# A change to a kernel

A Trainium2 kernel in raw Bass. Each change is traced through the code before it is run; then its result is given, and at the end why.

## The inputs

From the reference program:

~~~python
D_MODEL = 1024
BATCH = 1
SEQ = 256
DEPTH = 2
N_EVEN = (DEPTH + 1) // 2
N_ODD = DEPTH // 2
N_SUB = 3
RMS_EPS = 1e-6
FFN_RES = 0.5
D_FF = ((8 * D_MODEL // 3 + 127) // 128) * 128
POOL_WINDOWS = (2, 4, 8, 16)
POOL_GROUPS = len(POOL_WINDOWS)
POOL_DIM = D_MODEL // 2
POOL_GROUP_DIM = POOL_DIM // POOL_GROUPS
D_SSM = D_MODEL
SSD_HEADDIM = 64
SSD_HEADS = D_SSM // SSD_HEADDIM
SSD_GROUPS = 2
D_STATE = 128
CONV_K = 4
CONV_DIM = D_SSM + 2 * SSD_GROUPS * D_STATE
SSD_CHUNK = 128
IN_AB = POOL_DIM + D_SSM + CONV_DIM + SSD_HEADS
OUT_AB = POOL_DIM + D_SSM
MLA_HEADS = 16
QK_NOPE = 64
QK_ROPE = 32
V_DIM = 64
Q_LORA = 768
KV_LORA = 256
IN_MLA = Q_LORA + KV_LORA + QK_ROPE
ROPE_THETA = 10000.0
Q_BLOCK = 128
DEPTH_2 = 1
MEM_LEN = 256
HEAD_DIM = 64
N_HEADS = D_MODEL // HEAD_DIM
N_KV_GROUPS = 4
HEADS_PER_GROUP = N_HEADS // N_KV_GROUPS
CMP_BLOCK = 32
CMP_STRIDE = 16
SEL_BLOCK = 64
SEL_TOP_N = 16
WINDOW = 512
SEL_Q_CHUNK = 16
CONV_CH = D_MODEL
CONV_WIDTH = 31
def setup_inputs(seed=0):
    out = dict(first_inputs(seed))
    for name, value in second_inputs(seed + 1).items():
        if name != "x":
            out[name + "_2"] = value
    return out
def setup_inputs(seed=0):
    import zlib
    import numpy as np
    out = dict(_drawn_inputs(seed))
    spreads = {}
    factors = {'pool_scale': 6.117,
     'ssd_conv_b': 7.591,
     'ssd_d': 8.0,
     'ssd_norm_g': 4.305,
     'mla_q_norm_g': 8.0,
     'mla_kv_norm_g': 8.0,
     'norm_mix_g_2': 6.385,
     'conv_dw_b_2': 11.392,
     'conv_ln_g_2': 23.351,
     'conv_ln_b_2': 21.917,
     'cmp_pos_2': 3.568,
     'norm_x_g_2': 168.146,
     'norm_ffn_g_2': 11.502,
     'final_norm_g_2': 22.836}
    for name, (base, spread) in spreads.items():
        noise = np.random.default_rng([zlib.crc32(name.encode()), seed]).standard_normal(out[name].shape)
        drawn = base * np.exp(spread * noise) if base else spread * noise
        out[name] = __import__('jax').numpy.asarray(drawn.astype(out[name].dtype))
    for name, factor in factors.items():
        out[name] = (out[name] * factor).astype(out[name].dtype)
    return out
~~~

## The kernel

This version passes the check below. Parts that the changes do not touch are left out, as marked.

~~~python
from contextlib import ExitStack
import math
import numpy as np
import concourse.bass as bass
from concourse import mybir
F32 = mybir.dt.float32
F32R = mybir.dt.float32r
I32 = mybir.dt.int32
ALU = mybir.AluOpType
ACT = mybir.ActivationFunctionType
AX = mybir.AxisListType.X
P = 128
D = 1024
L = 256
QT = L // P
KT = D // P
FF = 2816
FT = FF // P
FG = FT // 2
# ... lines 20 to 25 left out
HEADS = 16
N_CMP = (L - 32) // 16 + 1
COLS = [("c", 8), ("mod_b", 144), ("norm_g", 48), ("pool_scale", 4), ("conv_w", 48), ("conv_b", 12),
        ("q_norm", 6), ("kv_norm", 2), ("ssd_norm", 8), ("mix", 8), ("dw_w", 248), ("dw_b", 8),
        ("ln_g", 8), ("ln_b", 8), ("nx", 8), ("nffn", 8)]
SMALL = [("pool_w", 512), ("w1", 2048), ("w2", 128),
# ... lines 32 to 35 left out
    at, out = 0, {}
# ... lines 37 to 40 left out
COL, NCOL = offsets(COLS)
SML, NSML = offsets(SMALL)
CST, NCST = offsets(CONST)
# ... lines 44 to 49 left out
def build(nc, a):
    n_stream = N_BLOCKS
    ctx = ExitStack()
    with ctx:
# ... lines 54 to 60 left out
            def up(self, by=1):
                self.n += by
                return by
# ... lines 64 to 73 left out
        cols = sb("cols", [P, NCOL])
        small = sb("small", [P, NSML])
        cst = sb("cst", [P, NCST])
# ... lines 77 to 79 left out
        cact = sb("cact", [P, KT])
        biasc = sb("biasc", [P, QT, 16, HEADS])
        st = sb("st", [P, 64])
        same_lane = sb("same_lane", [P, 4, 32])
        mod_lanes, mod_sum = sb("mod_lanes", [P, 16]), sb("mod_sum", [P, 4])
        rowv = sb("rowv", [P, 48])
        posi = sb("posi", [P, QT], I32)
# ... lines 87 to 90 left out
        ps = [ctx.enter_context(nc.psum_tensor(f"ps{i}", [P, 512], F32)) for i in range(8)]
        gate_dram = nc.dram_tensor("gate_scratch", [6, D], F32, kind="Internal").ap()
        u_dram = nc.dram_tensor("u_scratch", [HEADS, P, 384], F32, kind="Internal").ap()
        def col(name, i=0, n=1):
            return cols[:, COL[name][0] + i:COL[name][0] + i + n]
        def cs(name, lo=0, hi=None, rows=P):
            s, e = CST[name]
            return cst[0:rows, s + lo:(e if hi is None else s + hi)]
# ... lines 99 to 110 left out
        ident = cs("ident")
        V, A, T, G = Count("vector_steps"), Count("scalar_steps"), Count("tensor_steps"), Count("pool_steps")
        landed = [sem(f"block_landed{i}") for i in range(RING)]
        pair_bias = [sem(f"pair_bias_landed{i}") for i in range(3)]
        hi_done, lo_done, used = sem("block_hi_done"), sem("block_lo_done"), sem("block_used")
        mod_landed = [[sem(f"mod_landed{pair}{half}") for half in range(2)] for pair in range(3)]
        mod_step = sem("mod_product_added")
# ... lines 118 to 122 left out
        mod_cols, mod_added = sem("mod_columns"), sem("mod_added")
        mod_swapped, mod_summed, mod_gathered = sem("mod_blocks_swapped"), sem("mod_lanes_summed"), sem("mod_lanes_gathered")
        mod_taken = sem("mod_sum_taken")
# ... lines 126 to 131 stand in the diff
        def split_hi(act, h):
            s = h % RING
            act.wait_ge(landed[s], 16 * (h // RING + 1))
# ... lines 135 to 137 left out
        def split_lo(dve, h):
# ... lines 139 to 150 left out
            def _(act):
                split_hi(act, h)
# ... lines 153 to 156 left out
                def _(dve):
                    split_lo(dve, h)
# ... lines 159 to 161 left out
        def pay_lo():
            while lo_owed:
                h = lo_owed.pop(0)
                @block.vector
                def _(dve):
                    split_lo(dve, h)
        def pay_splits():
            pay_lo()
            while owed[0]:
                owed[0] -= 1
# ... lines 172 to 180 stand in the diff
                    for s in range(RING):
                        sp.wait_ge(lo_done, i * RING + (s - RING + 1))
                        sp.dma_start(raw[:, s, :], a["stream"][bass.ds(i * RING + s, 1), :, :]
                                     .rearrange("a p n -> p (a n)")).then_inc(landed[s], 16)
            def one(h):
                sp.wait_ge(lo_done, h - RING + 1)
                by_tile = BY_TILE <= h < BY_TILE + 24 or Z_BY_TILE <= h < Z_BY_TILE + 8 or LATENT <= h < LATENT + 8
                if by_tile:
                    base = BY_TILE if h >= BY_TILE else LATENT if h >= LATENT else Z_BY_TILE
                    first, tile = h - (h - base) % 8, (h - base) % 8
# ... lines 191 to 195 left out
                else:
# ... lines 197 to 201 left out
                    sp.dma_start(raw[:, h % RING, :], a["stream"][block_at, :, :]).then_inc(landed[h % RING], 16)
# ... lines 203 to 215 left out
            for h in range(n_stream // RING * RING, n_stream):
                one(h)
# ... lines 218 to 257 stand in the diff
                          .rearrange("p (t n) -> p t n", t=4)).then_inc(mod_landed[pair][half], 16)
        def mod_landings(c):
            if isinstance(c, int) and c < PRE:
                return 16 * (c // 3 + 1)
            return c * 16 - 16 * (PRE - 2)
        def mod_products(dve, c, ks, turns=PRE, first=False):
            for k in ks:
                half, t = k // 4, k % 4
                w = mraw[mod_pair(c)][half][:, t, :]
                if t == 0:
                    dve.wait_ge(mod_landed[mod_pair(c)][half], mod_landings(c))
                total = modp_first[c] if first else modp
                if k == 0:
                    if not first:
                        dve.wait_ge(mod_cols, turns)
                        if not isinstance(c, int) or c > turns:
# ... lines 274 to 284 stand in the diff
            for j in range(4):
# ... lines 286 to 294 stand in the diff
                dve.wait_ge(mod_gathered, n)
            VE.tensor_reduce(mod_lanes[:, :], mod_swap.rearrange("p (b r) -> p b r", r=32), AX, ALU.add).then_inc(mod_summed, 1)
        def mod_gather(pe, c, turns):
# ... lines 298 to 300 left out
            TE.matmul(ps[7][:, 0:16], same_lane[:, :, :].rearrange("p a b -> p (a b)"), mod_lanes[:, :],
                      start=True, stop=True).then_inc(mod_gathered, 1)
        def mod_take(act, c, turns):
# ... lines 304 to 307 left out
            for g in range(4):
                rows = slice(32 * g, 32 * g + 32)
                last = E.activation(mod_sum[rows, :], ps[7][rows, g:16:4], ACT.Copy)
            last.then_inc(mod_taken, 1)
        def mod_place(pool, c, turns):
# ... lines 313 to 315 left out
            bl = slice(COL["mod_b"][0] + c * 4, COL["mod_b"][0] + c * 4 + 4) if isinstance(c, int) \
                else bass.ds(c * 4 + COL["mod_b"][0], 4)
            GE.tensor_tensor(modc[:, sl], mod_sum[:, :], cols[:, bl], ALU.add).then_inc(mod_added, 1)
        def mod_add(dve, c, turns, place=0):
            dve.wait_ge(mod_cols, turns + 1)
            sl = slice(c * 4, c * 4 + 4) if isinstance(c, int) else bass.ds(c * 4, 4)
            bl = slice(COL["mod_b"][0] + c * 4, COL["mod_b"][0] + c * 4 + 4) if isinstance(c, int) \
                else bass.ds(c * 4 + COL["mod_b"][0], 4)
            sums = ps[7][:, place:place + 256].rearrange("p (a b) -> p a b", b=64)[:, :, 0]
            VE.tensor_tensor(modc[:, sl], sums, cols[:, bl], ALU.add).then_inc(mod_added, 1)
        @block.scalar
        def _(act):
# ... lines 328 to 361 stand in the diff
                @block.scalar
                def _(act):
                    act.wait_ge(A.sem, A.n)
                    if landed_first is not None:
                        act.wait_ge(landed_first.sem, landed_first.n)
                    for f, fs in enumerate(halves):
                        act.wait_ge(V.sem, src_ready[q, f])
                        E.activation(dst(q)[:, fs], src(q)[:, fs], ACT.Square, scale=1.0 / 32,
                                       accum_out=st[:, 2 * q + f:2 * q + f + 1]).then_inc(A.sem, A.up())
                @block.gpsimd
                def _(pool):
                    pool.wait_ge(A.sem, A.n)
                    GE.tensor_scalar(st[:, 8 + q:9 + q], st[:, 2 * q:2 * q + 1], st[:, 2 * q + 1:2 * q + 2], EPS,
                                       ALU.add, ALU.add).then_inc(G.sem, G.up())
                    pool.wait_ge(G.sem, G.n)
                    GE.tensor_tensor(st[:, 16 + q:17 + q], st[:, 8 + q:9 + q], st[:, 60:61], ALU.pow).then_inc(G.sem, G.up())
                pooled[q] = G.n
# ... lines 379 to 390 stand in the diff
                        VE.tensor_scalar(dst(q)[:, fs], src(q)[:, fs], st[:, 16 + q:17 + q], None, ALU.mult).then_inc(V.sem, V.up())
# ... lines 392 to 433 stand in the diff
        def squares(src, ready, late_mod=None):
            pooled, rooted, diag_at = {}, {}, {}
            start = A.n
            def square(q, f):
                fs = slice(f * 512, (f + 1) * 512)
                @block.scalar
                def _(act):
# ... lines 441 to 443 left out
                    E.activation(junk[:, 2 * q + f, :], src(q)[:, fs], ACT.Square, scale=1.0 / 32,
                                   accum_out=st[:, 2 * q + f:2 * q + f + 1]).then_inc(A.sem, A.up())
                pooled[q] = A.n
            def root(q):
                @block.gpsimd
                def _(pool):
# ... lines 450 to 453 left out
                    GE.tensor_tensor(st[:, 16 + q:17 + q], st[:, 8 + q:9 + q], st[:, 60:61], ALU.pow).then_inc(G.sem, G.up())
# ... lines 455 to 460 left out
            def _(act):
                act.wait_ge(G.sem, rooted[0])
                E.activation(rstd_diag[:, 0, :], ident, ACT.Copy, scale=st[:, 16:17]).then_inc(A.sem, A.up())
# ... lines 464 to 466 left out
            if late_mod is not None:
                @block.vector
                def _(dve):
                    mod_products(dve, late_mod, (6, 7), turns_at[late_mod])
            @block.vector
            def _(dve):
                dve.wait_ge(G.sem, rooted[1])
                VE.tensor_scalar(rstd_diag[:, 1, :], ident, st[:, 17:18], None, ALU.mult).then_inc(V.sem, V.up())
            diag_at[1] = (V.n, A.n)
            return diag_at
        x_ready = {}
        kt_ready = {}
# ... lines 479 to 485 stand in the diff
            if by_tokens:
                added = dict(src_ready)
                diag_at = squares(src, src_ready, late_mod)
                if after_squares is not None:
                    after_squares()
                    kept_before = A.n
            elif segs and segs[0] == (0, D):
                src = dst
            elif segs:
# ... lines 495 to 512 left out
                def _(pool):
                    pool.wait_ge(V.sem, V.n)
                    GE.tensor_tensor(st[:, 16:16 + 2 * n], st[:, 8:8 + 2 * n],
                                       st[:, 60:61].to_broadcast([P, 2 * n]), ALU.pow).then_inc(G.sem, G.up())
                @block.vector
                def _(dve):
                    dve.wait_ge(G.sem, G.n)
                    for q in range(QT):
                        for s, (b, e) in enumerate(segs):
                            i = q * n + s
                            VE.tensor_scalar(dst(q)[:, b:e], src(q)[:, b:e], st[:, 16 + i:17 + i], None, ALU.mult).then_inc(V.sem, V.up())
                        for f in range(2):
                            src_ready[q, f] = V.n
                src = dst
# ... lines 527 to 538 left out
            in_bank_of = (4, 5, 0, 1, 6, 7, 2, 3) if early == 4 else (2, 4, 0, 1, 6, 7, 5, 3)
            def transpose_tile(kt, qs):
                @block.tensor
# ... lines 542 to 547 stand in the diff
                    if late_mod is not None and kt == 5 and qs[0] == 1:
                        pe.wait_ge(mod_added, late_mod + 1)
                    if mods_before and kt == (5 if by_tokens else 3) and qs[0] == 0:
                        pe.wait_ge(mod_added, mods_before)
# ... lines 552 to 559 left out
                    for q in qs:
# ... lines 561 to 563 left out
                        else:
                            pe.wait_ge(V.sem, src_ready[q, kt // 4])
# ... lines 566 to 619 left out
                def _(dve):
                    dve.wait_ge(A.sem, hi_step[kt])
                    VE.tensor_tensor(lo2, src2, hi2.bitcast(F32), ALU.subtract).then_inc(V.sem, V.up())
# ... lines 623 to 628 left out
                    def _(pe):
                        pe.wait_ge(V.sem, added[QT - 1, 1])
                        mod_turn(pe, late_mod, place=L)
                    @block.vector
                    def _(dve):
                        mod_add(dve, late_mod, turns_at[late_mod], place=L)
# ... lines 635 to 649 left out
        def split_T(src, kt, n):
            @block.scalar
            def _(act):
# ... lines 653 to 655 left out
                E.activation(t_hi[:, kt:kt + n, :].rearrange("p a b -> p (a b)"), src, ACT.Copy).then_inc(A.sem, A.up())
            @block.vector
            def _(dve):
                dve.wait_ge(A.sem, A.n)
                VE.tensor_tensor(t_lo[:, kt:kt + n, :].rearrange("p a b -> p (a b)"), src,
                                   t_hi[:, kt:kt + n, :].rearrange("p a b -> p (a b)").bitcast(F32), ALU.subtract).then_inc(V.sem, V.up())
# ... lines 662 to 664 left out
        def gate_row(kind):
# ... lines 666 to 669 left out
            def _(pool):
                pool.wait_ge(mod_added, min(N_MOD, kind[0] // 4 + 2))
                pool.wait_ge(V.sem, V.n)
                GE.tensor_scalar(gcol[:, :], modc[:, kind[0]:kind[0] + 8], float(kind[1]), None, ALU.mult).then_inc(G.sem, G.up())
# ... lines 674 to 676 left out
                pool.dma_start(grow[:, :], line.to_broadcast([P, D])).then_inc(row_landed, 16)
# ... lines 678 to 848 left out
        def ffn(call, n_mod, mod0, residual, next_mod=None):
# ... lines 850 to 854 left out
            late_mod = n_mod == FG
# ... lines 856 to 1108 left out
        def add_residual(kind):
            for q in range(QT):
                for f in range(2):
                    @block.vector
                    def _(dve):
# ... lines 1114 to 1121 left out
                        if kind is not None:
# ... lines 1123 to 1126 left out
                            dve.wait_ge(V.sem, V.n)
                            VE.tensor_tensor(x[:, q, fs], x[:, q, fs], product[:, f, :], ALU.add).then_inc(V.sem, V.up())
                        else:
# ... lines 1130 to 1136 stand in the diff
                def gain_and_scale():
                    @block.vector
                    def _(dve):
# ... lines 1140 to 1142 left out
                        dve.wait_ge(mod_added, (max(sh, sc) + 8) // 4)
                        VE.scalar_tensor_tensor(out=sg[:, :], in0=modc[:, sc:sc + 8], scalar=1.0, in1=gain(0, 8),
                                                  op0=ALU.add, op1=ALU.mult).then_inc(V.sem, V.up())
# ... lines 1146 to 1152 stand in the diff
        def mod_at(layer, which):
# ... lines 1154 to 1160 stand in the diff
        xb = ar(0, 12, 259)
        xc = ar(3108, 12, L)
        up = ar(6180, 4, 272)
        zT = ar(7268, KT, L)
        xdt, xde = ar(9316, QT, D), ar(0, D)
# ... lines 1166 to 1169 left out
        state = ar(14984, D)
        btok = ar(16008, 2, P)
        dcol = ar(16264, KT)
        narrow_product(16, ps[2], ahead=4)
        narrow_at, dt_read = A.n, [0]
        @block.gpsimd
        def _(pool):
            pool.wait_ge(T.sem, T.n)
            pool.wait_ge(used, blocks["pe"])
            GE.memset(xb[:, :, 0:3], 0.0).then_inc(G.sem, G.up())
            GE.memset(up[:, :, 0:16], 0.0).then_inc(G.sem, G.up())
        gate_row((mod_at(0, 5), 1.0))
        def step_sizes():
            at = T.n
            @block.vector
            def _(dve):
                dve.wait_ge(T.sem, at)
                for q in range(QT):
                    VE.tensor_tensor(dtr[:, q, :], ps[7][:, q * 16:(q + 1) * 16], rowv[:, 0:16], ALU.add).then_inc(V.sem, V.up())
                dt_read[0] = V.n
                for odd in range(2):
                    part = slice(64 * odd, 64 * odd + 64)
                    VE.tensor_copy(dcol[part, :], rowv[part, 32 + odd:48:2]).then_inc(V.sem, V.up())
# ... lines 1193 to 1198 left out
            def _(act):
                act.wait_ge(V.sem, V.n)
                E.activation(dte, dtu, ACT.Exp).then_inc(A.sem, A.up())
                E.activation(alog, rowv[:, 16:32], ACT.Exp).then_inc(A.sem, A.up())
            @block.vector
            def _(dve):
                dve.wait_ge(A.sem, A.n)
                VE.tensor_scalar(dtu, dte, 1.0, None, ALU.add).then_inc(V.sem, V.up())
            @block.scalar
            def _(act):
                act.wait_ge(V.sem, V.n)
                E.activation(dtv, dtu, ACT.Ln).then_inc(A.sem, A.up())
            @block.vector
            def _(dve):
# ... lines 1213 to 1224 left out
                VE.tensor_tensor(adt, dtr, alog.unsqueeze(1).to_broadcast([P, QT, 16]), ALU.mult).then_inc(V.sem, V.up())
        copied, tapped, smooth_at, turned_up, by_step, gone = {}, {}, {}, {}, {}, {}
        small_at = {}
        def xbc_copy(pair, bank):
            dst = xb[:, 2 * pair:2 * pair + 2, 3:259] if pair < 6 else up[:, 2 * pair - 12:2 * pair - 10, 16:272]
            v_at, done = V.n, blocks["pe"]
            @block.scalar
            def _(act):
# ... lines 1233 to 1237 left out
                E.activation(dst, bank[:, :].rearrange("p (a b) -> p a b", b=L), ACT.Copy).then_inc(A.sem, A.up())
# ... lines 1239 to 1242 left out
            def _(act):
                act.wait_ge(A.sem, copied[pair])
                for tl in (2 * pair, 2 * pair + 1):
                    E.activation(xc[:, tl, :], xb[:, tl, 0:L], ACT.Identity, scale=col("conv_w", tl),
                                 bias=col("conv_b", tl)).then_inc(A.sem, A.up())
# ... lines 1248 to 1260 left out
            def _(act):
                act.wait_ge(V.sem, tapped[pair])
                E.activation(xc[:, 2 * pair:2 * pair + 2, :], xc[:, 2 * pair:2 * pair + 2, :], ACT.Silu).then_inc(A.sem, A.up())
# ... lines 1264 to 1285 left out
        def running_sums():
            @block.tensor
            def _(pe):
# ... lines 1289 to 1291 left out
                TE.matmul(ps[3][:, 32:48], cs("ones"), adt[:, 0, :], start=True, stop=True).then_inc(T.sem, T.up())
# ... lines 1293 to 1301 left out
            def _(act):
                act.wait_ge(V.sem, small_at["sums"])
                E.activation(dend, dend, ACT.Exp).then_inc(A.sem, A.up())
# ... lines 1305 to 1315 left out
            def _(act):
                act.wait_ge(T.sem, at)
                E.activation(btok[:, :, :].rearrange("p a b -> p (a b)"), ps[6][:, 0:2 * P], ACT.Copy).then_inc(A.sem, A.up())
# ... lines 1319 to 1344 left out
            def _(dve):
                dve.wait_ge(T.sem, at - 1)
                dve.wait_ge(A.sem, narrow_at)
                VE.tensor_copy(cbt, ps[7][:, :]).then_inc(V.sem, V.up())
            small_at["cb"] = V.n
            @block.scalar
            def _(act):
                act.wait_ge(T.sem, at)
                for g in range(2):
                    E.activation(state[:, g * 512:(g + 1) * 512], ps[2 + g][:, :], ACT.Copy).then_inc(A.sem, A.up())
# ... lines 1355 to 1400 left out
        def _(act):
            act.dma_start(u_dram, u_keep[:, :].unsqueeze(1)
                          .to_broadcast([HEADS, P, 384])).then_inc(scratch.sem, scratch.up(16))
# ... lines 1404 to 1562 left out
            def _(act):
                act.wait_ge(V.sem, gated_at[quad])
                E.activation(zT[:, two, :], xc[:, two, :], ACT.Square).then_inc(A.sem, A.up())
            square_at[quad] = A.n
        def pooled():
            @block.tensor
            def _(pe):
                pe.wait_ge(small_in.sem, small_in.n)
# ... lines 1571 to 1577 left out
            for half in range(2):
                @block.scalar
                def _(act):
                    act.wait_ge(T.sem, at)
                    for g in (2 * half, 2 * half + 1):
                        E.activation(t_hi[:, 8 + g, :], ps[2 + half][:, (g % 2) * L:(g % 2 + 1) * L], ACT.Copy,
                                     scale=col("pool_scale", g)).then_inc(A.sem, A.up())
# ... lines 1585 to 1618 left out
        def group_sums():
# ... lines 1620 to 1632 left out
            def _(dve):
                dve.wait_ge(T.sem, at)
                VE.tensor_scalar(wide, ps[7][:, :].rearrange("p (a b) -> p a b", b=P)[:, :, 0], 1.0 / 512, EPS, ALU.mult,
                                 ALU.add).then_inc(V.sem, V.up())
            at = V.n
            @block.gpsimd
            def _(pool):
                pool.wait_ge(V.sem, at)
                GE.tensor_tensor(root, wide, st[:, 60:61].to_broadcast([P, 4]), ALU.pow).then_inc(G.sem, G.up())
# ... lines 1642 to 1672 left out
                def _(dve):
                    dve.wait_ge(A.sem, y_hi[quad])
                    VE.tensor_tensor(t_lo[:, two, :], xc[:, two, :], t_hi[:, two, :].bitcast(F32), ALU.subtract).then_inc(V.sem, V.up())
# ... lines 1676 to 1678 left out
        def beside():
# ... lines 1680 to 1682 left out
            if between[0] == 2:
                group_scale()
                mod_first(PRE + FG)
            if between[0] in (7, 8, 9):
                @block.vector
                def _(dve):
                    mod_products(dve, PRE + FG, range(2 * between[0] - 14, 2 * between[0] - 12), turns_at[PRE + FG])
        turned["at"] = (V.n, A.n)
        meanwhile.append(beside)
        rows_product(12, D, kind=(mod_at(0, 5), 1.0), put_off=True, tile_of=lambda k: 8 + k if k < 4 else k - 4)
        meanwhile.clear()
# ... lines 1694 to 1703 stand in the diff
        vm = ar(8192, QT, D)
        latent = ar(10240, 4, 512)
        rows_of = ar(14544, L), ar(14800, L)
# ... lines 1707 to 1714 left out
        narrow_product(32, ps[2], ahead=4)
        narrow_at = A.n
        @block.vector
        def _(dve):
            dve.wait_ge(A.sem, entered)
            TWO_PI = 2 * math.pi
            parts, rest = [], TWO_PI
# ... lines 1722 to 1727 left out
            VE.tensor_copy(posf, posi[:, :]).then_inc(V.sem, V.up())
            dve.wait_ge(V.sem, V.n)
            for q in range(QT):
                VE.tensor_scalar(ang[:, q, :], cs("invf"), posf[:, q:q + 1], None, ALU.mult).then_inc(V.sem, V.up())
# ... lines 1732 to 1747 left out
        def _(act):
            act.wait_ge(V.sem, angles_at)
            E.activation(sinr, ang, ACT.Sin).then_inc(A.sem, A.up())
            E.activation(cosr, rnd, ACT.Sin).then_inc(A.sem, A.up())
# ... lines 1752 to 1783 left out
            def _(act):
                act.wait_ge(used, done)
                E.activation(squared[:, i, :], ps[4 + i][:, :], ACT.Square).then_inc(A.sem, A.up())
# ... lines 1787 to 1789 left out
        def token_sums(pairs, bank, at, read=0):
# ... lines 1791 to 1801 left out
        def root_of(mean, root):
            at = V.n
            @block.gpsimd
            def _(pool):
                pool.wait_ge(V.sem, at)
                GE.tensor_tensor(root, mean, st[:, 60:61].to_broadcast([P, 2]), ALU.pow).then_inc(G.sem, G.up())
            return G.n
        def root_on_all_rows(root, bank, root_at, rows):
# ... lines 1810 to 1818 left out
            def _(act):
                act.wait_ge(T.sem, at)
                E.activation(rows, bank, ACT.Copy).then_inc(A.sem, A.up())
            return A.n
        def scale_pair(i, rows, rows_at, slot):
            done = blocks["pe"]
            @block.vector
            def _(dve):
                dve.wait_ge(A.sem, rows_at)
                for t in range(2):
                    gain = col("kv_norm", t) if i == 0 else col("q_norm", 2 * i - 2 + t)
                    VE.scalar_tensor_tensor(out=latent[:, i, t * L:(t + 1) * L], in0=ps[4 + i][:, t * L:(t + 1) * L],
                                            scalar=gain, in1=rows, op0=ALU.mult, op1=ALU.mult).then_inc(V.sem, V.up())
            scaled = V.n
            @block.scalar
            def _(act):
                act.wait_ge(V.sem, scaled)
                act.wait_ge(used, tiles_used[0] if i else done)
                E.activation(t_hi[:, slot:slot + 2, :].rearrange("p a b -> p (a b)"), latent[:, i, :], ACT.Copy).then_inc(A.sem, A.up())
# ... lines 1838 to 1860 left out
        def _(dve):
            dve.wait_ge(T.sem, kv_sums)
            VE.tensor_scalar(kv_mean, sums_of(ps[1], 0), 1.0 / 256, EPS, ALU.mult, ALU.add).then_inc(V.sem, V.up())
# ... lines 1864 to 1887 left out
        def _(pe):
            pe.wait_ge(V.sem, kt_ready[8][0])
        early_sums = token_sums((1, 2), ps[4], 0)
        @block.vector
        def _(dve):
            dve.wait_ge(T.sem, early_sums)
            VE.tensor_scalar(q_early, sums_of(ps[4], 0), 1.0 / 768, EPS, ALU.mult, ALU.add).then_inc(V.sem, V.up())
# ... lines 1895 to 1899 left out
        def kv_unit(part, q, f, last_unit):
# ... lines 1901 to 1922 left out
            def keep():
                @block.scalar
                def _(act):
# ... lines 1926 to 1929 left out
                    src = ps[2 * q + f][:, :].rearrange("p (h d) -> p h d", d=P)
# ... lines 1931 to 1963 left out
        rows_product(6, D, chained=True, put_off=True)
# ... lines 1965 to 2033 left out
            def _(act):
                act.wait_ge(T.sem, prepped[h])
                E.activation(qk[0:96, h % 2, :], ps[4][0:96, :], ACT.Copy).then_inc(A.sem, A.up())
# ... lines 2037 to 2091 left out
            def _(act):
                act.wait_ge(T.sem, turned_p[h])
                E.activation(tmp[:, h % 2, 0:384], ps[6][:, 0:384], ACT.Copy).then_inc(A.sem, A.up())
# ... lines 2095 to 2117 left out
            def _(dve):
                dve.wait_ge(A.sem, hi_at)
                VE.tensor_tensor(t_lo[:, slot, :], ps[7][:, 0:L], t_hi[:, slot, :].bitcast(F32), ALU.subtract).then_inc(V.sem, V.up())
# ... lines 2121 to 2249 left out
        narrow_product(48, ps[2], ahead=4)
# ... lines 2251 to 2279 left out
            def _(dve):
                dve.wait_ge(A.sem, A.n)
                VE.tensor_tensor(cin[:, pair, 30:286], bank[:, 0:L], s, ALU.mult).then_inc(V.sem, V.up())
# ... lines 2283 to 2309 left out
        def _(pool):
            pool.wait_ge(V.sem, V.n)
            pool.wait_ge(A.sem, A.n)
            GE.memset(act_s[:, :, :], 0.0).then_inc(G.sem, G.up())
        def evac_cmp_in(pair, bank):
            b3 = bank[:, :].rearrange("p (a b) -> p a b", b=L)
            dst = cmp_in[pair]
            @block.scalar
            def _(act):
                act.wait_ge(T.sem, T.n)
                act.wait_ge(used, blocks["pe"])
                for half in range(2):
                    src = b3[64 * half:64 * half + 64]
# ... lines 2323 to 2336 left out
        def evac_q(dst, scale=1.0):
# ... lines 2338 to 2352 left out
        silu_at, cmp_mm = {}, {}
        for kind in range(2):
            src, zk = cmp_in[kind], zc_of[kind]
# ... lines 2356 to 2379 left out
        for which in range(2):
# ... lines 2381 to 2439 left out
        def fill_keep():
            while fill_todo:
# ... lines 2442 to 2444 left out
                if half == 1:
                    dst = (gconv, gattn)[pair // 4]
# ... lines 2447 to 2455 left out
                def _(act):
                    split_hi(act, ahead)
# ... lines 2458 to 2463 left out
                def _(dve):
                    split_lo(dve, ahead)
        @block.tensor
        def _(pe):
            keep_busy(ps[6], 7)
            pe.wait_ge(A.sem, kcmp_at[0])
# ... lines 2470 to 2505 left out
        def _(act):
            act.wait_ge(V.sem, V.n)
            E.activation(pn, pn, ACT.Exp).then_inc(A.sem, A.up())
# ... lines 2509 to 2549 left out
        def head_of(n):
            pr, rest = divmod(n, 4)
# ... lines 2552 to 2631 left out
            def _(act):
                act.wait_ge(T.sem, turned_n[n])
                E.activation(tmp[:, n % 2, 0:3 * P], ps[4 + n % 2][:, 0:3 * P], ACT.Copy).then_inc(A.sem, A.up())
            pt_kept[n] = A.n
        def pair_values(n):
# ... lines 2637 to 2639 left out
            def _(pe):
# ... lines 2641 to 2645 left out
                for kt in (1, 0):
                    for m in (n, n + 1):
                        _, h, br = head_of(m)
                        rows = slice(64 * (h % 2), 64 * (h % 2) + 64)
# ... lines 2650 to 2656 left out
            def _(act):
                act.wait_ge(T.sem, pv_done[4 * pr + 3])
                E.activation(qT[:, pr, :], ps[6 + pr % 2][:, 0:L], ACT.Copy).then_inc(A.sem, A.up())
# ... lines 2660 to 2676 left out
            def _(dve):
                dve.wait_ge(T.sem, sums_done[0])
                VE.tensor_scalar(mean, sum_bank(0)[:, 0:L], 1.0 / D, None, ALU.mult).then_inc(V.sem, V.up())
# ... lines 2680 to 2690 left out
            def _(act):
                act.wait_ge(V.sem, at)
                E.activation(by_pair(square, pr), by_pair(cv, pr), ACT.Square).then_inc(A.sem, A.up())
# ... lines 2694 to 2707 left out
            def _(dve):
                dve.wait_ge(T.sem, at)
                VE.tensor_scalar(wide, sum_bank(1)[:, 0:QT * P].rearrange("p (a b) -> p a b", b=P)[:, :, 0], 1.0 / D, EPS, ALU.mult, ALU.add).then_inc(V.sem, V.up())
# ... lines 2711 to 2713 left out
            def _(pool):
                pool.wait_ge(V.sem, at)
                GE.tensor_tensor(root, wide, st[:, 60:62], ALU.pow).then_inc(G.sem, G.up())
# ... lines 2717 to 2731 left out
            def _(dve):
                dve.wait_ge(T.sem, at)
                VE.tensor_copy(rstd, bank[:, L:2 * L]).then_inc(V.sem, V.up())
# ... lines 2735 to 2786 left out
            def _(act):
                act.wait_ge(A.sem, exp_done[N_PASS - 1])
                E.activation(st[:, 20:21], st[:, 20:21], ACT.Silu).then_inc(A.sem, A.up())
# ... lines 2790 to 2824 left out
                def _(act):
                    E.activation(by_pair(v, pr), by_pair(v, pr), ACT.Sigmoid).then_inc(A.sem, A.up())
                if v is gattn:
                    @block.vector
                    def _(dve):
                        dve.wait_ge(A.sem, A.n)
                        VE.tensor_tensor(by_pair(gattn, pr), by_pair(gattn, pr), by_pair(qT, pr), ALU.mult).then_inc(V.sem, V.up())
# ... lines 2832 to 2875 left out
                def _(dve):
                    dve.wait_ge(A.sem, y_hi[pr])
                    VE.tensor_tensor(t_lo[:, to, :], gattn[:, two, :], t_hi[:, to, :].bitcast(F32), ALU.subtract).then_inc(V.sem, V.up())
# ... lines 2879 to 2900 left out
        rows_product(KT, D, put_off=True, tile_of=out_tile)
# ... lines 2902 to 2908 left out
        def _(pe):
            pe.wait_ge(later.sem, later.n)
# ... lines 2911 to 2984 left out
        rows_product(KT, D, put_off=True)
# ... lines 2986 to 3046 left out
            def _(act):
                act.wait_ge(T.sem, x_turned[h])
                E.activation(tmp[:, h % 2, :], ps[7][:, :], ACT.Copy).then_inc(A.sem, A.up())
# ... lines 3050 to 3200 left out
def pack_small(i):
# ... lines 3202 to 3205 left out
    relb = np.concatenate([i["rel_bias_2"], np.zeros((96, 16), f)], axis=0)
# ... lines 3207 to 3258 left out
~~~

## The check

Each version is built for the chip and then run in the instruction-level simulator with its race detector on. The run must end, and the outputs must be finite and agree with the reference within bounds. A version can fail by a data race, a semaphore race, a deadlock, NaN or inf, wrong values, a read of memory that it has not written, or a refusal by the build. The simulator fills memory that was never written with NaN and refuses most reads of bytes that still belong to an earlier tile.

## Change 1, to the kernel above

~~~diff
--- before.py
+++ after.py
@@ -126,6 +126,7 @@
         inputs, later, scratch, stored = Count("inputs_landed"), Count("rows_landed"), Count("scratch_stored"), Count("output_stored")
         biasld, first_in = Count("bias_landed"), Count("columns_and_constants_landed")
         small_in, x_in, onehot_in = Count("small_weights_landed"), Count("x_landed"), Count("onehots_landed")
+        c_in, distance_in = Count("c_landed"), Count("distances_landed")
         block = ctx.enter_context(nc.Block())
         E, VE, TE, GE = nc.scalar, nc.vector, nc.tensor, nc.gpsimd
         blocks = {"pe": 0, "hi": 0, "lo": 0}
@@ -172,9 +173,10 @@
                 next_split()
         @block.sync
         def _(sp):
+            sp.dma_start(col("c", 0, 8), a["cols"][:, COL["c"][0]:COL["c"][1]]).then_inc(c_in.sem, c_in.up(16))
             for s in range(RING):
-                if s == 2:
-                    sp.wait_ge(mod_landed[0][1], 32)
+                if s == 0:
+                    sp.wait_ge(mod_landed[2][1], 16)
                 sp.dma_start(raw[:, s, :], a["stream"][s, :, :]).then_inc(landed[s], 16)
             def in_order(lo, hi):
                 with sp.Fori(lo, hi) as i:
@@ -218,40 +220,47 @@
         oh = ar(0, 512, parts=slice(0, 33))
         ohd = ar(512, 512, parts=slice(0, 32))
         relx = ar(1024, 16, parts=slice(0, 33))
+        rest = slice(COL["c"][1], NCOL)
         @block.gpsimd
         def _(pool):
-            for dst, src in ((cols[:, :], a["cols"]), (cst[:, :], a["const"])):
-                pool.dma_start(dst, src).then_inc(first_in.sem, first_in.up(16))
-            for dst, src in ((oh, a["onehot"][:, 0:512]), (ohd, a["onehot"][0:32, 512:1024]),
-                             (relx[0:32, :], a["small"][0:32, SML["relb"][0]:SML["relb"][1]])):
-                pool.dma_start(dst, src).then_inc(onehot_in.sem, onehot_in.up(16))
-            pool.dma_start(x[:, :, :], a["x"].rearrange("(q p) d -> p q d", p=P)).then_inc(x_in.sem, x_in.up(16))
-            for dst, src in ((rowv[:, :], a["rows"][0:1, :].to_broadcast([P, 48])), (posi[:, :], a["positions"])):
-                pool.dma_start(dst, src).then_inc(inputs.sem, inputs.up(16))
             GE.memset(relx[32:33, :], NEG).then_inc(G.sem, G.up())
             pool.wait_ge(G.sem, G.n)
             GE.memset(st[:, 60:62], -0.5).then_inc(G.sem, G.up())
+            pool.wait_ge(mod_landed[1][0], 16)
+            pool.dma_start(x[:, :, :], a["x"].rearrange("(q p) d -> p q d", p=P)).then_inc(x_in.sem, x_in.up(16))
+            for dst, src in ((cst[:, :], a["const"]), (cols[:, rest], a["cols"][:, rest])):
+                pool.dma_start(dst, src).then_inc(first_in.sem, first_in.up(16))
+            for dst, src in ((oh, a["onehot"][:, 0:512]), (relx[0:32, :], a["small"][0:32, SML["relb"][0]:SML["relb"][1]])):
+                pool.dma_start(dst, src).then_inc(onehot_in.sem, onehot_in.up(16))
+        @block.gpsimd
+        def _(pool):
+            for dst, src in ((rowv[:, :], a["rows"][0:1, :].to_broadcast([P, 48])), (posi[:, :], a["positions"])):
+                pool.dma_start(dst, src).then_inc(inputs.sem, inputs.up(16))
+            lanes = [cs("ident", 32 * g, 32 * g + 32).unsqueeze(1).to_broadcast([P, 4, 32]) for g in range(4)]
             pool.wait_ge(first_in.sem, first_in.n)
-            lanes = [cs("ident", 32 * g, 32 * g + 32).unsqueeze(1).to_broadcast([P, 4, 32]) for g in range(4)]
             GE.tensor_tensor(same_lane[:, :, :], lanes[0], lanes[1], ALU.add).then_inc(G.sem, G.up())
             for g in (2, 3):
                 pool.wait_ge(G.sem, G.n)
                 GE.tensor_tensor(same_lane[:, :, :], same_lane[:, :, :], lanes[g], ALU.add).then_inc(G.sem, G.up())
-            pool.wait_ge(mod_landed[1][1], 16)
-            pool.dma_start(small[:, :], a["small"]).then_inc(small_in.sem, small_in.up(16))
         PRE = 4
         modp, mod_swap = ar(1616, MODC), ar(2128, MODC)
         modp_first = [modp, tmp[:, 0, :], tmp[:, 1, :], act_s[:, 0, :]]
         mraw = [[ar(2128 + (2 * pair + half) * 4 * MODC, 4, MODC) for half in range(2)] for pair in range(3)]
         def mod_pair(c):
             return c % 3 if isinstance(c, int) and c < PRE else 1
-        def mod_load(act, half, c, extra=0):
+        def steps_before(c):
+            if isinstance(c, int) and c < PRE:
+                return 4 * c
+            return c * 8 - 16
+        def mod_load(act, half, c):
             if isinstance(c, int) and c < 3:
                 pass
-            elif isinstance(c, int) and c <= PRE:
-                act.wait_ge(mod_step, max((c - 3) * 8 + 4 * half + 4, extra))
+            elif isinstance(c, int) and c == 3:
+                act.wait_ge(mod_step, 4 * half + 4)
+            elif isinstance(c, int) and c == PRE:
+                act.wait_ge(mod_cols, PRE)
             else:
-                act.wait_ge(mod_step, c * 8 + 4 * (half - 1))
+                act.wait_ge(mod_step, steps_before(c) + 4 * (half - 1))
             pair = mod_pair(c)
             act.dma_start(mraw[pair][half], (a["mod_w"][c, half, :, :] if isinstance(c, int) else
                           a["mod_w"][bass.ds(c, 1), half, :, :].rearrange("a p n -> p (a n)"))
@@ -274,11 +283,11 @@
                             dve.wait_ge(mod_swapped, c - turns)
                     VE.tensor_scalar(total, w, cact[:, k:k + 1], None, ALU.mult).then_inc(mod_step, 1)
                 else:
-                    dve.wait_ge(mod_step, c * 8 + k)
+                    dve.wait_ge(mod_step, steps_before(c) + k)
                     VE.scalar_tensor_tensor(out=total, in0=w, scalar=cact[:, k:k + 1], in1=total,
                                               op0=ALU.mult, op1=ALU.add).then_inc(mod_step, 1)
         def mod_turn(pe, c, first=False, place=0):
-            pe.wait_ge(mod_step, c * 8 + 8)
+            pe.wait_ge(mod_step, steps_before(c) + 8)
             if not first:
                 pe.wait_ge(mod_added, c)
             total = modp_first[c] if first else modp
@@ -286,9 +295,18 @@
                 at, wide = (32 * (4 * c + j), 32) if first else (place + 64 * j, 64)
                 last = TE.matmul(ps[7][:, at:at + wide], total[:, j * P:(j + 1) * P], cs("ones", 0, wide), start=True, stop=True)
             last.then_inc(mod_cols, 1)
+        def mod_columns(pe, c):
+            for half in range(2):
+                pe.wait_ge(mod_landed[mod_pair(c)][half], mod_landings(c))
+            for j in range(4):
+                at = 32 * (4 * c + j)
+                for k in range(KT):
+                    last = TE.matmul(ps[7][:, at:at + 1], mraw[mod_pair(c)][k // 4][:, k % 4, j * P:(j + 1) * P],
+                                     cact[:, k:k + 1], start=k == 0, stop=k == KT - 1)
+            last.then_inc(mod_cols, 1)
         def mod_fold(dve, c, turns):
             n = c - turns
-            dve.wait_ge(mod_step, c * 8 + 8)
+            dve.wait_ge(mod_step, steps_before(c) + 8)
             VE.transpose(mod_swap, modp).then_inc(mod_swapped, 1)
             dve.wait_ge(mod_swapped, n + 1)
             if not isinstance(n, int) or n:
@@ -328,34 +346,48 @@
             for c in range(3):
                 for half in range(2):
                     mod_load(act, half, c)
-            act.wait_ge(first_in.sem, first_in.n)
+            act.wait_ge(c_in.sem, c_in.n)
             E.activation(cact[:, :], col("c", 0, 8), ACT.Silu).then_inc(A.sem, A.up())
+            for half in range(2):
+                mod_load(act, half, 3)
         silu_at = A.n
         def keep_busy(bank, n):
             for _i in range(n):
                 TE.matmul(bank[:, 0:P], ident, ident, start=True, stop=True)
-        def bias_products():
-            @block.tensor
-            def _(pe):
-                pe.wait_ge(G.sem, 2)
-                pe.wait_ge(onehot_in.sem, onehot_in.n)
-                TE.matmul(ps[0][0:16, :], relx, oh, start=True, stop=True).then_inc(T.sem, T.up())
-                for q in range(QT):
-                    for n in range(N_CMP):
-                        d0 = 256 + q * P - (16 * n + 31)
-                        last = TE.matmul(ps[1][:, (q * 16 + n) * 16:(q * 16 + n + 1) * 16], ohd[:, d0:d0 + P],
-                                         relx[0:32, :], start=True, stop=True)
-                last.then_inc(T.sem, T.up())
-            return T.n
-        def bias_keep(at):
-            @block.vector
-            def _(dve):
-                dve.wait_ge(T.sem, at)
+        u_at, bias_at, bias_kept = [0], {}, {}
+        def distance_load():
+            @block.gpsimd
+            def _(pool):
+                pool.wait_ge(V.sem, V.n)
+                pool.wait_ge(A.sem, A.n)
+                pool.wait_ge(T.sem, T.n)
+                pool.wait_ge(used, blocks["pe"])
+                for dst, src in ((ohd, a["onehot"][0:32, 512:1024]),
+                                 (relx[0:32, :], a["small"][0:32, SML["relb"][0]:SML["relb"][1]])):
+                    pool.dma_start(dst, src).then_inc(distance_in.sem, distance_in.up(16))
+        def bias_products(pe, q):
+            pe.wait_ge(distance_in.sem, distance_in.n)
+            if q:
+                pe.wait_ge(A.sem, bias_kept[q - 1])
+            for n in range(N_CMP):
+                d0 = 256 + q * P - (16 * n + 31)
+                last = TE.matmul(ps[6][:, L + n * 16:L + (n + 1) * 16], ohd[:, d0:d0 + P], relx[0:32, :], start=True, stop=True)
+            last.then_inc(T.sem, T.up())
+            bias_at[q] = T.n
+        def bias_keep(q):
+            @block.scalar
+            def _(act):
+                act.wait_ge(T.sem, bias_at[q])
+                E.activation(biasc[:, q, 0:N_CMP, :], ps[6][:, L:L + N_CMP * 16].rearrange("p (n h) -> p n h", h=16),
+                             ACT.Copy).then_inc(A.sem, A.up())
+            bias_kept[q] = A.n
+        def u_copy():
+            @block.vector
+            def _(dve):
+                dve.wait_ge(inputs.sem, inputs.n)
+                dve.wait_ge(T.sem, u_at[0])
                 VE.tensor_copy(u_keep[:, :], ps[0][0:16, 0:384]).then_inc(V.sem, V.up())
-                for q in range(QT):
-                    VE.tensor_copy(biasc[:, q, 0:N_CMP, :],
-                                     ps[1][:, q * 256:q * 256 + N_CMP * 16].rearrange("p (n h) -> p n h", h=16)).then_inc(V.sem, V.up())
-        def normalize(src, dst, src_ready, landed_first=None, scale_after=0):
+        def normalize(src, dst, src_ready, landed_first=None, scale_after=()):
             pooled = {}
             halves = (slice(0, 512), slice(512, 1024))
             for q in range(QT):
@@ -379,12 +411,9 @@
             @block.vector
             def _(dve):
                 if scale_after:
-                    dve.wait_ge(first_in.sem, first_in.n)
                     dve.wait_ge(A.sem, silu_at)
-                    for c in range(scale_after):
+                    for c in scale_after:
                         mod_products(dve, c, range(KT), first=True)
-                    for h in range(blocks["hi"]):
-                        split_lo(dve, h)
                 for q in range(QT):
                     dve.wait_ge(G.sem, pooled[q])
                     for f, fs in enumerate(halves):
@@ -392,42 +421,41 @@
                         src_ready[q, f] = V.n
         XN = AW - 2048
         first_norm = {(q, f): V.n for q in range(QT) for f in range(2)}
-        @block.scalar
-        def _(act):
-            for h in range(2):
-                split_hi(act, h)
-            for half in range(2):
-                mod_load(act, half, 3)
-        blocks["hi"] = 2
-        normalize(lambda q: x[:, q, :], lambda q: ar(XN, QT, D)[:, q, :], first_norm, landed_first=x_in, scale_after=2)
+        normalize(lambda q: x[:, q, :], lambda q: ar(XN, QT, D)[:, q, :], first_norm, landed_first=x_in, scale_after=(0, 2))
         blocks["hi"] = 3
         @block.scalar
         def _(act):
-            split_hi(act, 2)
+            for h in range(3):
+                split_hi(act, h)
         @block.vector
         def _(dve):
-            for c in range(2, PRE):
-                mod_products(dve, c, range(KT), first=True)
-            split_lo(dve, 2)
-        bias_at = bias_products()
+            for h in range(3):
+                split_lo(dve, h)
         @block.tensor
         def _(pe):
+            pe.wait_ge(A.sem, silu_at)
+            mod_columns(pe, 1)
             pe.wait_ge(first_in.sem, first_in.n)
-            pe.wait_ge(inputs.sem, inputs.n)
             mod_turn(pe, 0, first=True)
-            mod_turn(pe, 1, first=True)
-            keep_busy(ps[4], 8)
+            mod_columns(pe, 3)
             mod_turn(pe, 2, first=True)
-            keep_busy(ps[4], 6)
-            mod_turn(pe, 3, first=True)
+            pe.wait_ge(G.sem, 1)
+            pe.wait_ge(onehot_in.sem, onehot_in.n)
+            TE.matmul(ps[0][0:16, 0:384], relx, oh[:, 0:384], start=True, stop=True).then_inc(T.sem, T.up())
+        u_at[0] = T.n
         @block.vector
         def _(dve):
+            dve.wait_ge(first_in.sem, first_in.n)
             dve.wait_ge(mod_cols, PRE)
             VE.tensor_tensor(modc[:, 0:4 * PRE], ps[7][:, :].rearrange("p (a b) -> p a b", b=32)[:, :, 0], col("mod_b", 0, 4 * PRE), ALU.add).then_inc(mod_added, PRE)
         @block.scalar
         def _(act):
             for half in range(2):
-                mod_load(act, half, PRE, extra=8 * PRE)
+                mod_load(act, half, PRE)
+        @block.gpsimd
+        def _(pool):
+            pool.wait_ge(mod_landed[1][1], 32)
+            pool.dma_start(small[:, :], a["small"]).then_inc(small_in.sem, small_in.up(16))
         rstd_diag = ar(XN - 256, QT, P)
         junk = ar(XN, 2 * QT, 512)
         turns_at = {PRE + FG - 1: PRE, PRE + FG: PRE + 1, PRE + 2 * FG: PRE + 2}
@@ -479,7 +507,7 @@
         turned = {"at": (0, 0)}
         def turn(src, n_kt, segs=None, scale=None, shift=None, kt0=0, dst=None, ready=None, done=False, mods_before=0, early=4,
                  columns=None, late_mod=None, late_load=False, busy=0,
-                 after_squares=None):
+                 after_squares=None, filler=None):
             src_ready = ready or {(q, f): V.n for q in range(QT) for f in range(2)}
             by_tokens = bool(segs) and segs[0] == (0, D) and not done
             entry = (V.n, A.n)
@@ -542,6 +570,8 @@
                 def _(pe):
                     if kt == 0 and qs[0] == 0:
                         keep_busy(ps[4], busy)
+                        if filler is not None:
+                            filler(pe)
                         pe.wait_ge(A.sem, entry[1])
                     if after_squares is not None and in_bank_of[kt] == 5 and qs[0] == 0:
                         pe.wait_ge(A.sem, kept_before)
@@ -1130,7 +1160,7 @@
                             VE.tensor_tensor(x[:, q, fs], x[:, q, fs], ps[2 * q + f][:, :], ALU.add).then_inc(V.sem, V.up())
                         x_ready[q, f] = V.n
         def norm_x(gain, mods=None, ready=None, mods_before=0, early=4, late_mod=None, late_load=False, busy=0,
-                   after_squares=None):
+                   after_squares=None, filler=None):
             if mods is not None:
                 sh, sc = mods
                 before = A.n
@@ -1146,7 +1176,8 @@
                     return V.n
                 turn(lambda q: x[:, q, :], KT, [(0, D)], lambda k: sg[:, k:k + 1], lambda k: modc[:, sh + k:sh + k + 1],
                      dst=lambda q: ar(XN, QT, D)[:, q, :], ready=ready or dict(x_ready), done=ready is not None,
-                     mods_before=mods_before, early=early, columns=gain_and_scale, late_mod=late_mod, late_load=late_load, busy=busy)
+                     mods_before=mods_before, early=early, columns=gain_and_scale, late_mod=late_mod, late_load=late_load, busy=busy,
+                     filler=filler)
             else:
                 turn(lambda q: x[:, q, :], KT, [(0, D)], lambda k: gain(k, 1), None,
                      dst=lambda q: ar(XN, QT, D)[:, q, :], ready=dict(x_ready), early=early, busy=busy, after_squares=after_squares)
@@ -1154,7 +1185,7 @@
             return layer * 72 + which * 8
         owed[0] = RING - 3
         norm_x(lambda k, n: col("norm_g", k, n), (mod_at(0, 0), mod_at(0, 1)), ready=first_norm, mods_before=PRE)
-        bias_keep(bias_at)
+        u_copy()
         turned["at"] = (V.n, A.n)
         ffn(0, FG, PRE, (mod_at(0, 2), 0.5))
         norm_x(lambda k, n: col("norm_g", 8 + k, n), (mod_at(0, 3), mod_at(0, 4)), early=2, late_mod=PRE + FG - 1, busy=7)
@@ -1694,10 +1725,16 @@
         mod_first(PRE + FG + 1, place_free=True, halves=(0,))
         add_residual((mod_at(0, 5), 1.0))
         norm_x(lambda k, n: col("norm_g", 16 + k, n), (mod_at(0, 6), mod_at(0, 7)), late_mod=PRE + FG, late_load=True, busy=4)
+        distance_load()
         ffn(1, FG, PRE + FG + 1, (mod_at(0, 8), 0.5), next_mod=PRE + 2 * FG + 1)
-        norm_x(lambda k, n: col("norm_g", 24 + k, n), (mod_at(1, 0), mod_at(1, 1)), late_mod=PRE + 2 * FG, late_load=True, busy=7)
+        norm_x(lambda k, n: col("norm_g", 24 + k, n), (mod_at(1, 0), mod_at(1, 1)), late_mod=PRE + 2 * FG, late_load=True,
+               filler=lambda pe: bias_products(pe, 0))
+        bias_keep(0)
+        turned["at"] = (V.n, A.n)
         ffn(2, N_MOD - PRE - 2 * FG - 1, PRE + 2 * FG + 1, (mod_at(1, 2), 0.5))
-        norm_x(lambda k, n: col("norm_g", 32 + k, n), (mod_at(1, 3), mod_at(1, 4)), early=2, busy=7)
+        norm_x(lambda k, n: col("norm_g", 32 + k, n), (mod_at(1, 3), mod_at(1, 4)), early=2, filler=lambda pe: bias_products(pe, 1))
+        bias_keep(1)
+        turned["at"] = (V.n, A.n)
         squared = ar(0, 4, 512)
         qm = ar(2048, QT, 1536)
         kf = ar(5120, QT, 1536)
~~~

### Trace

1. The diff in order.
- New counters `c_in`, `distance_in`.
- SP loads `col("c",0,8)` on `c_in`; ring loads now wait `mod_landed[2][1] >= 16` at s == 0.
- Pool queue: memsets of `relx[32:33]` and `st[:,60:62]` first, then a wait on `mod_landed[1][0]`, then x, const, the rest of cols, oh, relx rows; `ohd` is dropped here, `small` moves later.
- `steps_before` replaces `c*8`; `mod_load` waits change; `mod_columns` puts turns 1 and 3 on TensorE.
- Scalar loads turn 3 after Silu.
- Bias products split: u in ps[0] early, per-q products in ps[6][:, 256:496] later; `distance_load` refills `ohd` and `relx`.
- `normalize` takes `(0, 2)`; splits 0 to 2 follow it; new PE order; `filler` in `turn`; `u_copy`, `bias_keep(q)`.

2. Step counts. Vector products run for c = 0 and 2 only: 16 increments of `mod_step` in place of 32. The diff gives `steps_before` for c < PRE as 4*c: 0 -> 0, 2 -> 8. For c = 4: 8*4-16 = 16. These match: c = 0 ends at 8, c = 2 at 16, c = 4 starts at 16. For a register c, `c * 8 - 16` is the same. Left-out lines could use `mod_step`; the shown users are all rewritten.

3. `mod_load` for c = 3: pair 0, wait `mod_step >= 4*half+4`. Turn 0 uses `mraw[0][0]` for steps 1 to 4 and `mraw[0][1]` for 5 to 8, so each half is free. For c = 4: pair 1, last read by `mod_columns(1)` on TensorE; `mod_cols >= 4` follows every PE turn, and PE matmuls complete in order. For c = 5: `steps_before(5)=24`, half 0 waits 20, i.e. turn 4's first four products; half 1 waits 24. Right.

4. Landings. `mod_landings(c)` for c < 4 is 16*(c//3+1): 16 for 0 to 2, 32 for 3. For c = 4 it is 64-32 = 32 on pair 1. `mod_landed[1][*]` gets 16 from c = 1 and 32 from c = 4. Pool waits `mod_landed[1][0] >= 16`: could a later increment meet it? Turn 4 loads only after `mod_cols` 4, which needs `cst`, loaded by Pool after that wait; so it is ordered. `small` waits `mod_landed[1][1] >= 32`, with the next increment on it after `mod_step` 24. Each is a ≥ wait on whole DMA counts. The SP wait `mod_landed[2][1] >= 16` has one incrementer; pair 2 is used only by c = 2.

5. Does the head deadlock? ACT: six loads, wait `c_in`, Silu, then `mod_load(3)` waits `mod_step` 4 and 8. `mod_step` comes from DVE products in `normalize`, which wait `silu_at` and landings of pair 0. DVE order: products 0, products 2, normalise (needs G from Pool, from ACT squares), split_lo. ACT squares sit after `mod_load(3)`. The products need no ACT beyond Silu, so no cycle. Pool: x DMA after `mod_landed[1][0]`. ACT squares wait `x_in`; Pool's pow uses `st[:,60:61]`. Pool's earlier block waits `first_in` for `same_lane` before normalise's Pool steps; `first_in` waits nothing circular. SP waits the sixth mod load. PE: `mod_columns(3)` waits 32 on pair 0, issued by ACT after `mod_step` 8; no dependence on PE. Closed.

6. `mod_first` products: `mod_products(first=True)` for c = 2 writes `modp_first[2]` = tmp[:,1,:]. `mod_turn(0)` needs `cs("ones")`, guarded by `first_in`. `mod_turn(2)` waits `mod_step >= 16`. `mod_columns(1)` is guarded by `silu_at` for cact and both halves' landings. `ones` is not used. Product: lhsT = w[:, j*128..] (128 rows by 128 columns), rhs = cact[:,k], sum over eight k: the column sum of w*c. That equals the DVE form followed by ones.

7. PSUM bits. `mod_columns` opens a group at column 32*(4c+j) with start at k = 0; the groups are consecutive, so no interleaving. Each start clears bits of the whole bank, but finished groups keep data. For c = 1, columns 128, 160, 192, 224; c = 3: 384 to 480. `mod_turn(0)` with width 32 fills 0 to 127, c = 2 fills 256 to 383. The final read takes b = 0 of each 32: all 16 written. The read `ps[7][:, :]....[:, :, 0]` touches only those columns. One fp32 column moving: N = 1 is legal. The dtypes are those of `mraw` and `cact`, F32 by the `sb`/`ar` defaults as the printed `raw` uses suggest; the helper lines are left out. Both are plain views, so they match.

8. `mod_cols` increments: turns 1, 0, 3, 2 give four in all on PE; readers wait 4. `modc[:,0:16]` adds `col("mod_b")`, from the rest of cols, guarded by `first_in`. Then `mod_added` is 4. Fine.

9. `c_in`'s DMA writes cols 0 to 7 and Pool writes `rest` from 8: disjoint. Other readers of cols rely on `first_in` transitively: gain reads after `mod_added` of DVE; the same DVE waited `first_in`. ACT use of `ident` in `squares` comes later, after Pool steps which waited `first_in`. PE's transposes use ident after its own `first_in` wait. `split_hi` does not touch cols.

10. Relx row 32: memset `G` 1 is awaited by `wait_ge(G.sem, G.n)` on Pool; PE waits `G.sem >= 1` and `onehot_in` (two DMAs, 32). relx and oh live in arena 0 to 1039; modp at 1616, mraw from 2128 on. Is the left-out `XN` region overlapping? Unchanged. The u matmul writes ps[0][0:16, 0:384] with N = 384, read in full by `u_copy` columns 0:384. Who else writes ps[0] before `u_copy`? The passing version held the same bank 0 across `norm_x`, with in_bank_of listing 0 among kt = 2, so its order is a question: banks for early = 4 are (4,5,0,1,6,7,2,3) and norm_x precedes `u_copy`.

11. Following that: by `in_bank_of` the first norm_x would turn kt 2 into bank 0, after the u product on PE and before `u_copy` in DVE program order. In the passing version `bias_keep(bias_at)` stood at the same spot and read ps[0] and ps[1]. The first call passes `ready`, so `done` is true and `by_tokens` false; the bank choice in lines 527 to 538 is left out, and some branch may use other banks. The u placement, bank and read are identical to before, so this hunk alters only the awaited count. The added `inputs` wait passes to DVE what PE used to wait, and later `rowv` readers on DVE follow.

12. `posi` and `rowv` readers: ACT's `alog` uses `rowv` after `V.n` waits later than `u_copy`; closed.

13. `distance_load`: Pool waits V, A, T, `used` at the current counts, then writes ohd (512 to 1023) and relx (1024 to 1039). Later writers in that region before bias q = 1? ffn(1) and ffn(2) run in between, and PE reads ohd in the second and third following norms. The arena use of ffn is left out; modp starts at 1616, mod_swap and mraw from 2128, and `squared = ar(0, 4, 512)` is written only after the last filler, by ACT. Its write waits `used, done`, behind PE in order. relx row 32 is not read: the products use `relx[0:32]`.

14. Are the arena bytes of `xb = ar(0,...)`, `xde = ar(0, D)` finished? They were read by SSD engines before `distance_load`; its waits cover all counted accesses. The u DMA reads `u_keep`, elsewhere.

15. ps[6] columns 256 to 495 in `filler`: at kt == 0, before `entry` is awaited. Who last read ps[6]? The preceding `ffn` and `add_residual` use banks: residual reads ps[2q+f], banks 0 to 3; ffn's bank use is left out. `pe.wait_ge(distance_in)` does not cover the reads of that ffn. Late mod sums sit in ps[7]. Transposes to bank 6 (kt 4) write columns where? Half a bank holds kt's 256 token columns, and `place=L` shows bank columns 256+ used beside tiles in ps[7]; so ps[6][:, L:] is chosen the same way.

16. Bank conflict: `bias_keep(0)` on ACT reads ps[6] after norm_x in program order, waiting only T. PE transposes kt 4 into ps[6], and ACT's `hi` copy follows in ACT order after a later T. `bias_keep` on ACT comes after these. The next PE write to ps[6] is `bias_products(1)`, in the norm_x after ffn(2). During norm_x itself, DVE or ACT may read ps[6]; PE writes there are ordered within one queue. The filler's `start` in ps[6] clears bits, but the transposes do not accumulate. `bias_products(1)` waits `bias_kept[0]`.

17. ffn's last reads of ps[6] against the filler: the up-products' evacuations feed the down-products, which PE has issued after waiting for them, so PE has those reads behind it if ps[6] holds up tiles; the deciding lines are left out. `biasc` columns are consumed later on by attention after A counts.

18. Weighing: head counts, landings and waits agree by arithmetic; no certain fault appears. The riskiest access is the filler's write of ps[6] before `entry`, leaning on PE having awaited ffn's evacuations. The forecast is a pass, with a race as the remaining chance.

Verdict before the run: it passes the check (chance of passing: 70 in 100).

### Result

The version passed the check. It also gave the right result on a Trainium2 chip.

## Why change 1 passed

A near version failed with a data race:

~~~text
RaceCondition: Single-core race (core 0)
READ(same_lane) without proper synchronization with prior op WRITE(same_lane) which is Pool instruction #21, but this READ is only synchronized with Pool instructions through #18.
Prior Instruction I-707 :  PL TensorTensor wait:S[pool_steps]>=8 out=[dt.float32@same_lane_set:[[128, 128], [1, 128]]] in=[dt.float32@same_lane_set:[[128, 128], [1, 128]], dt.float32@cst_set+96:[[913, 128], [0, 4], [1, 32]]] op=AluOpType.add  update:S[pool_steps]++1
[cut]
~~~

From that version to this one:

~~~diff
--- before.py
+++ after.py
@@ -237,4 +237,10 @@
             for dst, src in ((rowv[:, :], a["rows"][0:1, :].to_broadcast([P, 48])), (posi[:, :], a["positions"])):
                 pool.dma_start(dst, src).then_inc(inputs.sem, inputs.up(16))
+            lanes = [cs("ident", 32 * g, 32 * g + 32).unsqueeze(1).to_broadcast([P, 4, 32]) for g in range(4)]
+            pool.wait_ge(first_in.sem, first_in.n)
+            GE.tensor_tensor(same_lane[:, :, :], lanes[0], lanes[1], ALU.add).then_inc(G.sem, G.up())
+            for g in (2, 3):
+                pool.wait_ge(G.sem, G.n)
+                GE.tensor_tensor(same_lane[:, :, :], same_lane[:, :, :], lanes[g], ALU.add).then_inc(G.sem, G.up())
         PRE = 4
         modp, mod_swap = ar(1616, MODC), ar(2128, MODC)
@@ -449,10 +455,4 @@
         @block.gpsimd
         def _(pool):
-            lanes = [cs("ident", 32 * g, 32 * g + 32).unsqueeze(1).to_broadcast([P, 4, 32]) for g in range(4)]
-            pool.wait_ge(first_in.sem, first_in.n)
-            GE.tensor_tensor(same_lane[:, :, :], lanes[0], lanes[1], ALU.add).then_inc(G.sem, G.up())
-            for g in (2, 3):
-                pool.wait_ge(G.sem, G.n)
-                GE.tensor_tensor(same_lane[:, :, :], same_lane[:, :, :], lanes[g], ALU.add).then_inc(G.sem, G.up())
             pool.wait_ge(mod_landed[1][1], 32)
             pool.dma_start(small[:, :], a["small"]).then_inc(small_in.sem, small_in.up(16))
~~~

The weakest place is `same_lane`, which Pool builds in three adds and whose only printed reader outside those adds is the matmul in `mod_gather`. The lines that keep it right are the adds' position ahead of `normalize`.

Here the two memsets bring `pool_steps` to 1 and 2, the adds to 3, 4 and 5, and `normalize` to 6 through 9. Its `pooled` counts are 7 and 9. VectorE's `dve.wait_ge(G.sem, pooled[q])` therefore cannot pass before all three adds have counted, and TensorE likely inherits that order through VectorE's later steps. The waits at the head of `mod_gather` are left out.

The near version put the adds after `normalize`. Its `pooled` counts become 4 and 6, and the adds take 7, 8 and 9. The message fits: the named write waits `S[pool_steps]>=8`, so it is the third add, #21. The read is synchronized only through #18, likely the last `ALU.pow`. The message does not name the reader; the `mod_gather` matmul is likely.

The deciding rule comes from the message: a read by another engine needs a chain of waits reaching the prior write. The Trainium skill's big-picture page agrees that engines run in parallel and synchronize only through semaphores. The near version on a chip: not run.

The trace in hindsight. The forecast was right. Steps 2 to 5 carried it, with landings, `mod_step` counts and load order that recount correctly. Step 5 put the `same_lane` adds "before normalise's Pool steps", but only against deadlock; no step followed the read of `same_lane`, the near version's fault.

Step 11 is false in "this hunk alters only the awaited count": the hunk also cuts the product from 512 to 384 columns and drops the `biasc` copies. Step 13 is false in "the second and third following norms": the fillers run in the first and second `norm_x` after `distance_load()`.

Step 7's dtypes and steps 10, 11 and 13 to 17 lean on left-out lines. The pass settles the doubts about `ps[0]` and `ps[6]` for the checker; the chip's result was right.

To carry over. When work on a counting semaphore is moved past other steps of the same engine, list the readers that relied on a later step's count, and check that some wait still reaches a count at or above the moved work's last increment.
